# A change to a kernel

A Trainium2 kernel in raw Bass. Each change is traced through the code before it is run; then its result is given, and at the end why.

## The inputs

From the reference program:

~~~python
D_MODEL = 1024
BATCH = 1
SEQ = 512
DEPTH = 1
DEC_BATCH = 8
DEC_SEQ = 8
PAST_LEN = 4096
PAGE_SIZE = 128
EPS = 1e-6
D_FF = ((8 * D_MODEL // 3 + 127) // 128) * 128
GLA_WIDTH = D_MODEL // 2
GLA_HEADS = 4
GLA_DV = GLA_WIDTH // GLA_HEADS
GLA_DK = GLA_DV // 2
GLA_QK_WIDTH = GLA_HEADS * GLA_DK
GLA_GATE_RANK = 16
GLA_TAU = 16.0
GLA_CHUNK = 16
S5_WIDTH = D_MODEL - GLA_WIDTH
S5_P = 16
S5_GROUPS = S5_WIDTH // S5_P
S5_N = 64
S5_DT_MIN = 0.001
S5_DT_MAX = 0.1
MIX_WIDTH = GLA_WIDTH + S5_WIDTH
CROSS_HEADS = 4
CROSS_DH = D_MODEL // CROSS_HEADS
MEM_LEN = 256
IN_SIZES = (GLA_QK_WIDTH, GLA_QK_WIDTH, GLA_WIDTH, GLA_GATE_RANK, GLA_WIDTH, S5_WIDTH)
IN_WIDTH = sum(IN_SIZES)
SPLIT_POINTS = tuple(int(s) for s in np.cumsum(IN_SIZES)[:-1])
kernel_name = "hymba_gla_s5_macaron_decode_step"
~~~

The reference program's inputs, by name, type and shape:

~~~text
x_prompt: float32 [1, 512, 1024]
x_sample: float32 [8, 8, 1024]
state_gla: float32 [1, 8, 4, 64, 128]
state_s5_re: float32 [1, 8, 32, 64]
state_s5_im: float32 [1, 8, 32, 64]
cache_mem_k: float32 [1, 8, 256, 4, 256]
cache_mem_v: float32 [1, 8, 256, 4, 256]
mem_prompt: float32 [1, 256, 1024]
g_ffn1: float32 [1, 1024]
w_ffn1_gu: float32 [1, 1024, 5632]
w_ffn1_down: float32 [1, 2816, 1024]
g_mix: float32 [1, 1024]
w_in: float32 [1, 1024, 2064]
w_gla_gate: float32 [1, 16, 256]
b_gla_gate: float32 [1, 256]
g_gla_out: float32 [1, 128]
s5_lambda_re: float32 [1, 32, 64]
s5_lambda_im: float32 [1, 32, 64]
s5_log_dt: float32 [1, 32]
s5_b_re: float32 [1, 32, 64, 16]
s5_b_im: float32 [1, 32, 64, 16]
s5_c_re: float32 [1, 32, 16, 64]
s5_c_im: float32 [1, 32, 16, 64]
s5_d: float32 [1, 32, 16]
s5_w_glu: float32 [1, 32, 16, 16]
s5_b_glu: float32 [1, 32, 16]
w_out: float32 [1, 1024, 1024]
g_cross: float32 [1, 1024]
g_mem: float32 [1, 1024]
w_cq: float32 [1, 1024, 1024]
w_ckv: float32 [1, 1024, 2048]
w_co: float32 [1, 1024, 1024]
g_ffn2: float32 [1, 1024]
w_ffn2_gu: float32 [1, 1024, 5632]
w_ffn2_down: float32 [1, 2816, 1024]
g_final: float32 [1024]
~~~

## The kernel

This version passes the check below. Parts that the changes do not touch are left out, as marked.

~~~python
import math
from contextlib import ExitStack
import concourse.bass as bass
from concourse import mybir
F32 = mybir.dt.float32
F32R = mybir.dt.float32r
I32 = mybir.dt.int32
ALU = mybir.AluOpType
ACT = mybir.ActivationFunctionType
AX = mybir.AxisListType.X
P = 128
D = 1024
KD = D // P
TP, NB, BT = 512, 8, 8
TS = NB * BT
T = TP + TS
# ... lines 17 to 22 left out
H, DK, DV, RANK = 4, 64, 128, 16
# ... lines 24 to 31 left out
M = 256
CD = 256
# ... lines 34 to 38 left out
MW = 10752
C_ID, C_SCAN, C_MASK, C_CHUNK, C_BATCH = 0, P, P + T, P + T + 7 * CH, P + T + 7 * CH + C5P
C_END = C_BATCH + NB
G_FFN1, G_MIX, G_CROSS, G_FFN2, G_FINAL, G_MEM = range(6)
def hymba_kernel(nc, A, O, consts):
    with ExitStack() as ctx:
        def sb(name, shape, dt=F32):
            return ctx.enter_context(nc.sbuf_tensor(name, shape, dt))
# ... lines 47 to 50 left out
        def S(name):
            if name not in sems:
                sems[name] = ctx.enter_context(nc.semaphore(name))
            return sems[name]
        cst = sb("cst", [P, C_END])
        ident = cst[:, C_ID:C_ID + P]
# ... lines 57 to 65 left out
        Xs = alias("Xs", 2 * KD * T)
        xh = sb("xh", [P, KD, T], F32R)
        xl = sb("xl", [P, KD, T], F32R)
        Hs = alias("Hs", 2 * KD * T)
# ... lines 70 to 81 left out
        AR = sb("AR", [P, 16 * T + MW])
        PR = AR[:, 0:16 * T].rearrange("p (f t) -> p f t", t=T)
        MM = AR[:, 16 * T:16 * T + MW]
        def view(base, at, *dims):
            n = 1
            for d in dims:
                n *= d
            v = base[:, at:at + n]
            if len(dims) == 1:
                return v
            names = "abcd"[:len(dims)]
            return v.rearrange(f"p ({' '.join(names)}) -> p {' '.join(names)}",
                               **{k: d for k, d in zip(names[1:], dims[1:])})
        PS = ctx.enter_context(nc.psum_tensor("PS", [P, 8, 512], F32))
        def bank(b, *dims, at=0, rows=P):
            n = 1
            for d in dims:
                n *= d
            v = PS[0:rows, :, :].rearrange("p b n -> p (b n)")[:, b * 512 + at:b * 512 + at + n]
            if len(dims) == 1:
                return v
            names = "abcd"[:len(dims)]
            return v.rearrange(f"p ({' '.join(names)}) -> p {' '.join(names)}",
                               **{k: d for k, d in zip(names[1:], dims[1:])})
# ... lines 106 to 146 left out
        ktmp = AR[0:P5, 0:G * P5].rearrange("p (g q) -> p g q", g=G)
        nat = view(MM, 5120, 4, P)
        nat2 = view(MM, 5632, 4, P)
        x0n = view(MM, 6144, 2, P)
        x0sn = view(MM, 6400, 2, P)
        u2 = view(Xs, 0, G, C5)
        SF = Xs[:, 2304:6400]
# ... lines 154 to 157 left out
        SG = Xs[:, 6400:8704]
        XS = view(SG, 0, G, C5)
        keep5 = view(SG, 0, G, C5P)
        wglu = view(Xs, 8704, 4, P)
        zin_tmp = SF[:, 2048:4096]
        zT = view(SG, 0, 4, T)
        sig = view(Xs, 0, T)
        sog = view(Xs, 576, T)
        s1o = view(MM, 8448, 3, P)
        Snew = view(AR, 12 * T, 2, NB, DV)
        KVT = view(MM, 0, 16, M)
        KVN = view(MM, 4096, 2, 2 * D)
        mh = view(ARr, 8 * T, KD, M)
        ml = view(ARr, 16 * T + 4608, KD, M)
        mnat = view(AR, 0, 2, D)
# ... lines 173 to 185 stand in the diff
        yst = view(MM, NT * D, 3, NT)
        xin = view(MM, 0, NT, D)
        gnat = us[0:6 * KD, 0:P]
        groups = []
        def add(kind, src, nblk, K, row0, cols, **kw):
            n0 = sum(g["n"] for g in groups)
            groups.append(dict(kind=kind, src=src, n=nblk, K=K, row0=row0, cols=cols, n0=n0, **kw))
        def ffn(which):
            f0 = 0
            for i, nf in enumerate(FGROUPS):
                add("gu", A[f"w_ffn{which}_gu"], 2 * nf, KD, 0, (f0 * P, F + f0 * P, P), f0=f0 + (which - 1) * FT)
                add("down", A[f"w_ffn{which}_down"], KD, nf, f0 * P, (0, P, 2 * P),
                    norm=(1 if which == 1 else 4) if i == 2 else None, half=True)
                f0 += nf
        ffn(1)
        add("proj", A["w_in"], 8, KD, 0, (0, P, 2 * P), f0=0, first=True)
        add("proj", A["w_in"], 8, KD, 0, (D + RANK, D + RANK + P, 2 * P), f0=8)
        add("down", A["w_out"], KD, KD, 0, (0, P, 2 * P), norm=2, half=False)
        add("kv", A["w_ckv"], 16, KD, 0, (0, P, 2 * P))
        add("q", A["w_cq"], KD, KD, 0, (0, P, 2 * P))
        add("down", A["w_co"], KD, KD, 0, (0, P, 2 * P), norm=3, half=False)
        ffn(2)
        W_IN, W_OUT, KV, W_Q, W_O, FFN2 = 6, 8, 9, 10, 11, 12
        MIX = "WWWW" + 4 * "KKKW" + "KKKK"
        mix = [(groups[W_OUT if c == "W" else KV], MIX[:i].count(c)) for i, c in enumerate(MIX)]
        M0 = groups[W_OUT]["n0"]
# ... lines 212 to 215 left out
        kb_in = [S(f"kb_in{i}") for i in range(4)]
# ... lines 217 to 220 left out
        mm_done = S("mm_done")
        ps_free = S("ps_free")
# ... lines 223 to 225 left out
        ss, rt, r_ready = S("ss"), S("rt"), S("r_ready")
        g_scaled, g_act, u_scaled, hid, hid_hi, hid_lo = (S(n) for n in (
            "g_scaled", "g_act", "u_scaled", "hid", "hid_hi", "hid_lo"))
        gla_out, s5_out, kv_out = S("gla_out"), S("s5_out"), S("kv_out")
# ... lines 230 to 243 left out
        def _(e):
            def load_x(k):
                e.dma_start(xin[:, 0:4, k * P:(k + 2) * P],
                            A["x_prompt"][0, :, k * P:(k + 2) * P].rearrange("(n p) d -> p n d", p=P)).then_inc(kb_in[k // 2], 16)
            def parameters(i):
                with nc.allow_non_contiguous_dma(reason="16-column rows of w_in, small parameters"):
                    if i == 1:
                        for a in range(2):
                            e.dma_start(nat2[0:G, 0, a * 64:(a + 1) * 64], A["s5_lambda_re"][0]).then_inc(S("d_s5"), 16)
                            e.dma_start(nat2[0:G, 1, a * 64:(a + 1) * 64], A["s5_lambda_im"][0]).then_inc(S("d_s5"), 16)
                        e.dma_start(sm[:, 0, :], A["s5_log_dt"].broadcast_to([P, G])).then_inc(S("d_s5"), 16)
                    if 2 <= i <= 3:
# ... lines 256 to 259 left out
                        e.dma_start(nat[:, :, 64 * a:64 * a + 64],
                                    A[("s5_c_re", "s5_c_im")[a]][0].rearrange("(j g) p n -> (g p) j n", j=4)).then_inc(S("d_s5"), 16)
                    if i == 4:
                        e.dma_start(dd, A["s5_d"][0].rearrange("g p -> p g")).then_inc(S("d_s5"), 16)
# ... lines 264 to 267 left out
                    if i == 5:
                        e.dma_start(wzg, A["w_in"][0, :, D:D + RANK].rearrange("(k p) r -> p k r", p=P)).then_inc(S("wzg_in"), 16)
                        e.dma_start(wgate[0:RANK, :], A["w_gla_gate"][0]).then_inc(S("d_gla"), 16)
                        e.dma_start(bgate, A["b_gla_gate"][0].rearrange("(f p) -> p f", p=P)).then_inc(S("d_gla"), 16)
                        e.dma_start(ggla, A["g_gla_out"][0].rearrange("(p a) -> p a", a=1)).then_inc(S("d_gla"), 16)
                        e.dma_start(bglu, A["s5_b_glu"][0].rearrange("(j g) p -> (g p) j", j=4)).then_inc(S("glu_in"), 16)
# ... lines 274 to 282 left out
            e.dma_start(ident, consts[:, C_ID:C_ID + P]).then_inc(S("mem_in"), 16)
            e.dma_start(xin[0:TS, 4, :], A["x_sample"].rearrange("b t d -> (b t) d")).then_inc(s_x, 16)
            load_x(0)
            load(0)
            load_x(2)
            load_x(4)
            load(1)
            load_x(6)
            e.dma_start(cst[:, C_SCAN:C_BATCH], consts[:, C_SCAN:C_BATCH]).then_inc(S("cst_in"), 16)
            for a in (0, TS):
# ... lines 293 to 300 stand in the diff
                    e.wait_ge(S("zt_mm"), L5)
                    for f in range(2):
                        e.dma_start(S0[:, f, :, :], A["state_gla"][0, :, 2 * f:2 * f + 2].rearrange("b q d e -> (q d) b e")).then_inc(S("s0_in"), 16)
                    e.wait_ge(S("s1o_ok"), 1)
                    for a, nm in enumerate(("re", "im")):
                        for j in range(2):
                            e.dma_start(O[f"s5_{nm}_s"][0].rearrange("(j b) g n -> j (b g) n", j=2)[j],
                                        s1o[:, j, 64 * a:64 * a + 64]).then_inc(s5_out, 16)
                        e.dma_start(O[f"s5_{nm}_p"][0, 0], s1o[0:G, 2, 64 * a:64 * a + 64]).then_inc(s5_out, 16)
# ... lines 310 to 326 stand in the diff
                w = min(P, T - j * P)
                e.wait_ge(S("yo_a" if j % 2 else "yo_d"), j // 2 + 1)
                dst = O["y_p"][0, j * P:(j + 1) * P, :] if j < 4 else O["y_s"].rearrange("b t d -> (b t) d")
                e.dma_start(dst, yo[0:w, j, :]).then_inc(y_out, 16)
            e.wait_ge(y_out, 16 * NT)
        @block.gpsimd
        def _(e):
            e.memset(mean_d[:], 1.0 / D).then_inc(s_const, 1)
# ... lines 335 to 350 left out
            TTT, TSC = e.tensor_tensor, e.tensor_scalar
            def own(ins):
                mark(ins, "pool_own")
# ... lines 354 to 382 left out
            def s5_parameters():
# ... lines 384 to 437 left out
                for out, U, V, p_r, p_i, n, name in ((WT, Bb, BV, prr, pir, L5, "wt_ok"), (CA, cU, cV, pr, pi, L5 + 1, "ca_ok")):
# ... lines 439 to 448 left out
                    e.sem_inc(S(name), 1)
# ... lines 450 to 467 left out
                for w in (1, 2, 4, 8, 16, 32):
                    times(tc[:, :, w:2 * w], sg[:, :, w:2 * w], tc[:, :, 0:w], sg[:, :, 0:w], wide(cs, w), wide(sn, w),
                          view(AR, 0, G, w), view(AR, 2048, G, w))
                    if w < 32:
                        double()
                own(TSC(sg[64:128], sg[64:128], -1.0, None, ALU.mult))
                e.sem_inc(S("tables_ok"), 1)
# ... lines 475 to 477 left out
            e.wait_ge(mm_done, groups[W_IN]["n0"] + 2)
            e.memset(TT, 0.0).then_inc(S("tt_zero"), 1)
            e.wait_ge(mm_done, groups[W_OUT]["n0"] + 2)
# ... lines 481 to 484 left out
            e.wait_ge(ps_free, groups[W_OUT]["n0"] + 2)
            mark(TSC(PR[:, 0:2, :], PR[:, 0:2, :], DK ** -0.5, None, ALU.mult), "q_ok")
            e.wait_ge(S("scan_ok"), 1)
            mark(e.memset(XS[:, :, 0:1], 0.0), "xs_ends")
            mark(e.tensor_copy(XS[:, :, C5P:C5], x0.rearrange("p b g -> p g b")), "xs_ends")
            e.wait_ge(S("xs_ok"), 2)
            e.memset(SCp, 0.0).then_inc(S("sc_zero"), 1)
            e.memset(SCs, 0.0).then_inc(S("sc_zero"), 1)
# ... lines 493 to 506 stand in the diff
        @block.tensor
        def _(e):
            mark = Mark(e)
            def mm(out, lhsT, rhs, start=True, stop=True, **kw):
                return e.matmul(out, lhsT, rhs, start=start, stop=stop, **kw)
            def dense(n, par, K, xa, xb, width=TH, parts=2, ready=None, first_k=0, inside=None, each=None):
                e.wait_ge(w_lo, n + 3)
                e.wait_ge(ps_free, n + 1)
                last = None
                for i in range(K):
# ... lines 517 to 519 left out
                    for wi, (w, x) in enumerate(((wh, xa), (wh, xb), (wl, xa))):
                        for j in range(parts):
                            last = mm(bank(2 * par + j, width), w[:, par, k * P:(k + 1) * P],
# ... lines 523 to 528 left out
                last.then_inc(mm_done, 1)
            def dense_group(gi, xa, xb, ready=None, in_first=None, **kw):
                g = groups[gi]
# ... lines 532 to 551 left out
            e.transpose(bank(1, 6 * KD), gnat, ident[0:6 * KD, 0:6 * KD]).then_inc(S("lam_mm"), 1)
            e.wait_ge(s_x, 16)
            def turn_x(k):
                e.wait_ge(kb_in[k // 2], 16)
# ... lines 556 to 567 left out
            def s5_turn():
                e.wait_ge(S("d_s5"), 16 * 12)
                e.transpose(bank(4, G), nat2[0:G, 0, :], ident[0:G, 0:G])
                e.transpose(bank(4, G, at=G), nat2[0:G, 1, :], ident[0:G, 0:G]).then_inc(S("lam_mm"), 1)
# ... lines 572 to 619 left out
            e.wait_ge(ps_free, groups[W_OUT]["n0"] + 2)
# ... lines 621 to 670 left out
            e.transpose(bank(2, P, at=2 * P, rows=G), sm[:, 14, :], ident).then_inc(S("s1_mm"), 1)
# ... lines 672 to 809 left out
            def turn_memory(k):
                if k == 0:
                    e.wait_ge(S("mem_ok"), 2)
                    e.wait_ge(S("snew_ok"), NB)
                if k >= 2:
                    e.wait_ge(S("memx_lo"), k - 1)
                for j in range(2):
                    last = e.transpose(bank(4 + k % 2, P, at=j * P), mnat[:, j, k * P:(k + 1) * P], ident)
                last.then_inc(S("memt_mm"), 1)
            for n, (g, i) in enumerate(mix, M0):
                if g is groups[KV]:
                    dense(n, n % 2, KD, mh, ml, width=M, parts=1, ready=(S("memx_lo"), 0) if i == 0 else None)
                elif i == 0:
# ... lines 823 to 826 left out
            def turn_kv(r):
                if r >= 2:
                    e.wait_ge(S("nat_ok"), r - 1)
                for j in range(4):
                    last = e.transpose(bank(6 + r % 2, P, at=j * P), KVT[:, 4 * (r % 4) + j, (r // 4) * P:(r // 4 + 1) * P], ident)
                last.then_inc(S("nat_mm"), 1)
            n0 = groups[W_Q]["n0"]
            dense(n0, 0, KD, xh, xl, ready=(x_lo, 16), inside=(lambda: rms(2), KD - 3))
            e.wait_ge(ps_free, n0 + 2)
# ... lines 836 to 918 stand in the diff
            def turn_out(j, k0, k1):
                w = min(P, T - j * P)
                for k in range(k0, k1):
                    e.wait_ge(S("yy_ok"), k + 1)
                    last = e.transpose(bank(YB[j], P, at=k * P, rows=w), yy[:, k, j * P:j * P + w], ident)
                return last
# ... lines 925 to 928 left out
            e.wait_ge(ps_free, groups[-1]["n0"] + groups[-1]["n"] + 2)
            turn_out(2, 0, KD - 1)
            e.wait_ge(acc_ready, 8 * 5)
            for j in range(NT):
                last = mm(bank(2, 1, at=j), acc[:, j * P:(j + 1) * P], mean_d[:, 0:1])
# ... lines 934 to 940 left out
        def _(e):
            mark = Mark(e)
            def conv(n):
# ... lines 944 to 947 left out
                e.wait_ge(mm_done, n + 1)
                e.activation(wh[:, n % 2, 0:K * P], raw[:, n % 4, 0:K * P], ACT.Copy).then_inc(w_hi, 1)
# ... lines 950 to 959 left out
            def norm_in(m, i, par):
                e.wait_ge(acc_ready, i * 2 + (8 * m + par - 1))
                k = i * 2 + par
                if m < 4:
                    e.activation(chunk(xh, k), chunk(h, k), ACT.Copy,
                                 scale=gains[:, gain_of[m], bass.ds(k, 1)]).then_inc(x_hi, 1)
                e.activation(sq[:, par, :], chunk(h, k), ACT.Square).then_inc(sq_ready, 1)
                if m == 4:
                    e.activation(chunk(yy, k), chunk(h, k), ACT.Copy,
                                 scale=gains[:, G_FINAL, bass.ds(k, 1)]).then_inc(S("yy_ok"), 1)
            def rms(m):
                e.wait_ge(ss, m + 1)
                mark(e.activation(R[:], bank(4, T), ACT.Ln, bias=eps[:]), "act_own")
                e.activation(R[:], R[:], ACT.Exp, scale=-0.5).then_inc(rt, 1)
            def ffn(gi, m):
                for i in range(len(FGROUPS)):
                    g, d = groups[gi + 2 * i], groups[gi + 2 * i + 1]
                    def hidden(i, n, par, g=g):
# ... lines 978 to 980 left out
                        else:
                            e.wait_ge(hid, i + (g["f0"] + 1))
                            e.activation(chunk(yh, i), us[:], ACT.Copy).then_inc(hid_hi, 1)
                    def down(i, n, par, d=d):
                        if d["norm"] is not None:
                            e.wait_ge(ps_free, n + 3)
# ... lines 987 to 996 left out
            for k in range(KD):
                e.wait_ge(x_ev, k + 1)
                e.activation(xh[:, k, :], h[:, k, :], ACT.Copy, scale=gains[:, G_FFN1, k:k + 1]).then_inc(x_hi, 1)
# ... lines 1000 to 1007 left out
            for r in range(8):
                e.wait_ge(S("win_mm"), r + 1)
                e.activation(Win[:, 4 * r:4 * r + 4, :], bank(4 + r % 2, 4, P), ACT.Copy).then_inc(S("win_ok"), 1)
# ... lines 1011 to 1016 left out
            with nc.allow_non_contiguous_dma(reason="16 columns a row"):
                e.wait_ge(S("tt_zero"), 2)
                for gi in range(8):
                    e.dma_start(wglu[16 * gi:16 * gi + 16, :, 16 * gi:16 * gi + 16],
                                A["s5_w_glu"][0].rearrange("(j g) p q -> g p j q", j=4)[gi]).then_inc(S("glu_in"), 16)
            for s in range(0, L5, 2):
                e.wait_ge(S("ut_mm"), s + 1)
                e.activation(UT[:, :, s, :], bank(s % 4, G, P5, rows=C5), ACT.Copy).then_inc(S("ut_ok"), 1)
            for r in (1, 3):
                e.wait_ge(S("u2_mm"), r + 1)
                e.activation(u2[:, 7 * r:7 * r + 7, :], bank(r, 7, C5), ACT.Copy).then_inc(S("u2_a"), 1)
            for r in range(5):
# ... lines 1029 to 1033 left out
                for a in (0, 64):
                    e.activation(dw[64 - a:128 - a], d[a:a + 64, :, 0:C5P], ACT.Copy).then_inc(S("dw_ok"), 1)
# ... lines 1036 to 1039 left out
            for half in range(2):
                gg = slice(16 * half, 16 * half + 16)
                e.wait_ge(S("scan_ok"), 1)
                e.activation(zin[0:64, gg, :], zz[64:128, gg, :], ACT.Copy).then_inc(S("swap_a"), 1)
            e.wait_ge(S("s1_ok"), 1)
            e.wait_ge(S("swap_a"), 2)
            for r in range(8):
                e.wait_ge(S("y_mm"), r + 1)
                for t in range(2):
                    e.activation(Y2[:, 4 * t:4 * t + 4, 64 * r:64 * r + 64].rearrange("p t (g q) -> p g t q", g=4),
                                 bank(r, 4, L5, P5, rows=C5)[:, :, 4 * t:4 * t + 4, :], ACT.Gelu_apprx_tanh).then_inc(S("y_g"), 1)
            def decay(lv):
                TL = T if LEVELS[lv] <= 4 else TP
                e.wait_ge(S("rel_ok"), 2 * lv + 2)
                e.activation(E[lv % 2][:, :, 0:TL], E[lv % 2][:, :, 0:TL], ACT.Exp, scale=1.0 / TAU).then_inc(S("e_ok"), 1)
            e.wait_ge(S("ke_rel"), 2)
            e.activation(ke_rel, ke_rel, ACT.Exp, scale=1.0 / TAU).then_inc(S("ke_exp"), 1)
            decay(0)
            decay(1)
            e.activation(EB, zb, ACT.Exp, scale=1.0 / TAU).then_inc(S("eb_ok"), 1)
            for f in range(4):
# ... lines 1061 to 1063 left out
                e.activation(sig.rearrange("p (a t) -> p a t", a=2), PS[:, 2 * (f % 2):2 * (f % 2) + 2, 0:TH], ACT.Sigmoid,
                             bias=bglu[:, f:f + 1]).then_inc(S("sig_ok"), 1)
                e.wait_ge(S("so_ok"), f + 1)
                e.activation(yh[:, 4 + f, :], sog, ACT.Copy).then_inc(S("mix_hi"), 1)
            for j in range(NT):
                w = 2 * P if j < 4 else P
                e.wait_ge(S("ktok_mm"), j + 1)
                e.activation(ktok[:, j, 0:w], bank(7 - 4 * (j % 2), w), ACT.Copy).then_inc(S("ktok_ok"), 1)
# ... lines 1072 to 1086 left out
            e.activation(oroot, oroot, ACT.Exp, scale=-0.5).then_inc(S("ort"), 1)
            for hd in range(H):
                e.wait_ge(S("og_ok"), hd + 2)
                e.activation(yh[:, hd, :], og[:, hd, :], ACT.Copy).then_inc(S("mix_hi"), 1)
            e.dma_start(mnat, A["mem_prompt"][0].rearrange("(j p) d -> p j d", p=P)).then_inc(S("mem_in"), 16)
            def memory_squares():
# ... lines 1093 to 1095 left out
                e.activation(mst[:, 2:4], mst[:, 0:2], ACT.Sqrt, bias=eps[:], scale=1.0 / D).then_inc(S("mrt"), 1)
            def norm2(i, n, par):
                k = 2 * i + par
                if k == 0:
                    e.wait_ge(gla_out, 32)
                if k == 4:
                    e.wait_ge(S("snew_ok"), 2 * NB)
                    for f in range(2):
                        e.dma_start(O["gla_s"][0, :, 2 * f:2 * f + 2].rearrange("b q d e -> (q d) b e"),
                                    Snew[:, f, :, :]).then_inc(gla_out, 16)
                e.wait_ge(ps_free, n + 3)
# ... lines 1107 to 1109 left out
                if k == 2:
                    for q in range(KD):
                        e.wait_ge(S("memt_mm"), q + 1)
                        e.activation(mh[:, q, :], bank(4 + q % 2, M), ACT.Copy, scale=gains[:, G_MEM, q:q + 1]).then_inc(S("memx_hi"), 1)
            for n, (g, i) in enumerate(mix, M0):
                conv(n + 2)
                if g is groups[W_OUT]:
                    norm2(i // 2, n, i % 2)
            def keep_memory(i, n, par):
                if n == groups[W_Q]["n0"] + 2:
                    e.wait_ge(S("nat_ok"), 8)
                    for j in range(2):
                        for a, nm in enumerate(("mem_k", "mem_v")):
# ... lines 1123 to 1160 stand in the diff
            mark(e.activation(yst[:, 0, :], bank(2, NT), ACT.Ln, bias=eps[:]), "act_own")
            e.activation(yst[:, 0, :], yst[:, 0, :], ACT.Exp, scale=-0.5).then_inc(rt, 1)
            for j in (1, 3):
                e.wait_ge(S("yst_ok"), 1)
                e.wait_ge(S("y_tr"), j + 1)
                e.activation(yo[:, j, :], bank(YB[j], D), ACT.Copy, scale=yst[:, 0, j:j + 1]).then_inc(S("yo_a"), 1)
            e.wait_ge(s5_out, 16 * 6)
            e.wait_ge(gla_out, 64)
        @block.vector
        def _(e):
            mark = Mark(e)
            TTT, TSC, STT, CP = e.tensor_tensor, e.tensor_scalar, e.scalar_tensor_tensor, e.tensor_copy
            def own(ins):
                mark(ins, "dve_own")
            def conv(n):
                if n >= len(blocks):
                    return
# ... lines 1178 to 1180 left out
            def group(gi, body, hook=None, after=None):
                g = groups[gi]
                for i in range(g["n"]):
                    n = g["n0"] + i
# ... lines 1185 to 1190 left out
                    e.wait_ge(mm_done, n + 3)
# ... lines 1192 to 1216 left out
            def down(g):
                def body(i, n, par):
                    k = i * 2 + par
                    hk = chunk(h, k)
                    STT(two(hk), halves(2 * par), 0.5 if g["half"] else 1.0, two(hk), ALU.mult, ALU.add).then_inc(ps_free, 1)
                return body
            def normed(g):
                def after(i, n, par):
                    e.wait_ge(ps_free, n + 3)
# ... lines 1226 to 1229 left out
            def ffn(gi, m):
                for i in range(len(FGROUPS)):
                    g = groups[gi + 2 * i]
                    def hidden(i, n, par, g=g):
                        if par == 0:
                            TTT(two(gs[:]), halves(0), two(R[:]), ALU.mult).then_inc(g_scaled, 1)
                            e.wait_ge(g_scaled, i + (g["f0"] + 1))
                            e.sem_inc(ps_free, 1)
                        else:
                            TTT(two(us[:]), halves(2), two(R[:]), ALU.mult).then_inc(ps_free, 1)
                            e.wait_ge(ps_free, n + 3)
# ... lines 1241 to 1266 left out
            e.sem_inc(w_lo, 2)
            e.sem_inc(mm_done, 2)
            e.sem_inc(ps_free, 2)
# ... lines 1270 to 1292 left out
            def proj(f0, scales):
                def body(i, n, par):
                    f = i * 2 + (f0 + par)
                    TTT(two(chunk(PR, f)), halves(2 * par), two(R[:]), ALU.mult).then_inc(ps_free, 1)
# ... lines 1297 to 1306 left out
            for s in range(1, L5, 2):
                e.wait_ge(S("ut_mm"), s + 1)
                CP(UT[:, :, s, :], bank(s % 4, G, P5, rows=C5)).then_inc(S("ut_v"), 1)
# ... lines 1310 to 1329 left out
            for half in range(2):
                gg = slice(16 * half, 16 * half + 16)
                own(CP(zin[64:128, gg], zz[0:64, gg]))
                e.wait_ge(S("swap_a"), half + 1)
# ... lines 1334 to 1337 left out
            e.sem_inc(S("s1_ok"), 1)
# ... lines 1339 to 1381 left out
            to_end(TP, T, BT).then_inc(S("ke_rel"), 1)
# ... lines 1383 to 1387 left out
            for j in range(NT):
                w = H * DV if j < 4 else 2 * DV
                e.wait_ge(S("vtok_mm"), j + 1)
                CP(vtok[:, j, 0:w], bank(j % 2, w)).then_inc(S("vtok_ok"), 1)
# ... lines 1392 to 1441 left out
            for i, B in enumerate((4, 0, 2, 1, 3)):
                e.wait_ge(S("o_mm"), (1, 2, 3, 4, 5)[i])
                n = part_of(B).stop - part_of(B).start
                CP(o_tok[:, part_of(B), :], bank(2 if B == 4 else 4 + B, n, DV)).then_inc(S("o_sb"), 1)
# ... lines 1446 to 1454 left out
            e.wait_ge(S("rs_ok"), H)
            e.wait_ge(S("ot_mm"), 1)
            STT(og[:, :, TP:T], bank(3, H, TS), ggla[:, 0:1], PR[:, 8:12, TP:T], ALU.mult, ALU.mult).then_inc(S("og_ok"), 1)
# ... lines 1458 to 1466 left out
            def sample_states(k):
                e.wait_ge(S("kvs_mm"), 1)
                f, b0 = k // 2, (k % 2) * 4
                for b in range(b0, b0 + 4):
                    t1 = TP + b * BT + BT - 1
                    STT(Snew[:, f, b, :], S0[:, f, b, :], EB[:, f, t1:t1 + 1],
                        PS[:, 4 + 2 * f + b // 4, (b % 4) * DV:(b % 4 + 1) * DV], ALU.mult, ALU.add).then_inc(S("snew_ok"), 1)
            def memory_scale():
# ... lines 1475 to 1477 left out
                for j in range(2):
                    mark(TSC(mnat[:, j, :], mnat[:, j, :], mst[:, 2 + j:3 + j], None, ALU.mult), "mem_ok")
            for n, (g, i) in enumerate(mix, M0):
                e.wait_ge(mm_done, n + 3)
                if g is groups[KV]:
                    CP(KVT[:, i, :], bank(2 * (n % 2), M)).then_inc(ps_free, 1)
                    conv(n + 2)
                    continue
                STT(two(h[:, i, :]), halves(2 * (n % 2)), 1.0, two(h[:, i, :]), ALU.mult, ALU.add).then_inc(ps_free, 1)
# ... lines 1487 to 1489 left out
                e.wait_ge(ps_free, n + 3)
# ... lines 1491 to 1493 left out
                if i == 2:
                    for k in range(KD):
                        e.wait_ge(S("memx_hi"), k + 1)
                        STT(ml[:, k, :], bank(4 + k % 2, M), gains[:, G_MEM, k:k + 1], mh[:, k, :].bitcast(F32),
                            ALU.mult, ALU.subtract).then_inc(S("memx_lo"), 1)
            def keep_memory(i, n, par):
                if n == groups[W_Q]["n0"]:
                    for r in range(8):
# ... lines 1502 to 1559 stand in the diff
            newton(yst[:, 0, :], bank(2, NT), yst[:, 1, :], "yst_ok")
            for j in (0, 2, 4):
                w = min(P, T - j * P)
                e.wait_ge(S("y_tr"), j + 1)
                mark(TSC(yo[0:w, j, :], bank(YB[j], D, rows=w), yst[0:w, 0, j:j + 1], None, ALU.mult), "yo_d")
_INS = ["x_prompt", "x_sample", "state_gla", "state_s5_re", "state_s5_im", "cache_mem_k", "cache_mem_v", "mem_prompt",
# ... lines 1566 to 1568 left out
_OUTS = [("y_p", (1, TP, D)), ("y_s", (NB, BT, D)), ("gla_p", (1, 1, H, DK, DV)), ("s5_re_p", (1, 1, G, N5)),
         ("s5_im_p", (1, 1, G, N5)), ("mem_k", (1, 1, M, H, CD)), ("mem_v", (1, 1, M, H, CD)),
         ("gla_s", (1, NB, H, DK, DV)), ("s5_re_s", (1, NB, G, N5)), ("s5_im_s", (1, NB, G, N5))]
def constants():
# ... lines 1573 to 1576 left out
    c[:, C_SCAN:C_SCAN + T] = np.where(t < TP, t % CH, t % BT) != 0
# ... lines 1578 to 1581 left out
    c[:, C_BATCH:C_BATCH + NB] = np.arange(P)[:, None] // BT == np.arange(NB)[None, :]
    return c
def kernel(**inputs):
# ... lines 1585 to 1589 left out
    arrays, A, O = {}, {}, {}
    for name in _INS:
        a = _np.ascontiguousarray(inputs[name])
        arrays[f"in_{name}"] = a
        A[name] = nc.dram_tensor(f"in_{name}", a.shape, _mybir.dt.from_np(a.dtype), kind="ExternalInput").ap()
# ... lines 1595 to 1597 left out
    for name, shape in _OUTS:
        O[name] = nc.dram_tensor(f"out_{name}", shape, _mybir.dt.float32, kind="ExternalOutput").ap()
# ... lines 1600 to 1602 left out
~~~

## The check

Each version is built for the chip and then run in the instruction-level simulator with its race detector on. The run must end, and the outputs must be finite and agree with the reference within bounds. A version can fail by a data race, a semaphore race, a deadlock, NaN or inf, wrong values, a read of memory that it has not written, or a refusal by the build. The simulator fills memory that was never written with NaN and refuses most reads of bytes that still belong to an earlier tile.

## Change 1, to the kernel above

~~~diff
--- before.py
+++ after.py
@@ -173,13 +173,21 @@
         msq = view(Xs, 8192, D)
         qT = PR[:, 0:8, :]
         PT = view(AR, 8 * T, H, 2, TP)
-        KB = [view(Xs, 4096, 2, D), view(Xs, 6144, 2, D), view(MM, 0, 2, D), view(MM, 2048, 2, D)]
-        KBT = view(MM, 8192, KD, M)
+        KB = [view(Hs, 2048 * i, 2, D) for i in range(4)]
+        KB += [view(Xs, 4096, 2, D), view(Xs, 6144, 2, D), KB[0], KB[1]]
+        VB = [KB[2], KB[3], KB[4], KB[5], view(MM, 0, 2, D), view(MM, 2048, 2, D), view(AR, 2048, 2, D), KB[4]]
+        KBT = [[view(Hs, 8192, 2, M), view(Hs, 8704, 2, M), view(AR, 8704, 2, M), view(MM, 10240, 2, M)],
+               [view(Xs, 2048 + 512 * i, 2, M) for i in range(4)]]
         pp = view(Xs, 0, H, M)
         att = view(Xs, 1024, 16)
         os = view(Xs, 1040, 2, M)
-        qz = view(Xs, 2048, KD, NB, 4 * BT)
-        PTz = view(MM, 4096, 2, H, NB, 4 * BT)
+        attd = view(Xs, 1552, 16)
+        ppd = view(Xs, 8192, 2, M)
+        qz = view(MM, 8192, KD, NB, 4 * BT)
+        PTz = view(AR, 0, 2, H, NB, 4 * BT)
+        ROWS = dict(prompt=(1, 2, 4, 5), decode=(3, 6))
+        EXPS = dict(prompt=(4, 8, 12, 17), decode=(13, 18))
+        TURNS = dict(prompt=(1, 2, 3, 5), decode=(4, 6))
         yy = PR[:, 0:8, :]
         YB = (4, 6, 0, 4, 6)
         yo = view(MM, 0, NT, D)
@@ -293,8 +301,16 @@
                 e.dma_start(cst[a:a + TS, C_BATCH:C_END], consts[0:TS, C_BATCH:C_END]).then_inc(S("cst_in"), 16)
             load(2)
             load(3)
+            def load_cache(n):
+                if n >= 4:
+                    e.wait_ge(kb_in[n % 4], 16 * (n // 4 + 1))
+                kv_src = A["cache_mem_k" if n < NB else "cache_mem_v"][0, n % NB]
+                e.dma_start((KB + VB)[n], kv_src.rearrange("(j p) h d -> p j (h d)", p=P)).then_inc(kb_in[n % 4], 16)
             for n in range(4, groups[W_O]["n0"] + 4):
                 load(n)
+                if n > groups[W_Q]["n0"] and (n - groups[W_Q]["n0"]) % 2 and n < groups[W_O]["n0"]:
+                    e.wait_ge(mm_done, M0 + MIX.rindex("W") + 3)
+                    load_cache((n - groups[W_Q]["n0"]) // 2)
                 if n % 2:
                     parameters((n - 3) // 2)
                 if n == groups[W_OUT]["n0"] + 5:
@@ -310,17 +326,20 @@
                     e.wait_ge(S("st_ok"), 2 * NCH)
                     for f in range(2):
                         e.dma_start(O["gla_p"][0, 0, 2 * f:2 * f + 2].rearrange("q d e -> (q d) e"), Sall[:, f, NCH, :]).then_inc(gla_out, 16)
-            for n in range(2 * NB):
-                if n < 2:
+            for n in range(4, 2 * NB):
+                if n == 4:
                     e.wait_ge(mm_done, groups[W_O]["n0"] + 2)
-                elif n < 4:
+                elif n in (6, 7):
+                    e.wait_ge(S("kbt_mm"), 4 * (n - 6) + 4)
+                elif 8 <= n < 12:
+                    e.wait_ge(S("kbt_mm"), 4 * (n - 6) + 4)
+                elif n == 12:
                     e.wait_ge(S("s_mm"), 4)
-                elif n < 4 + NB:
-                    e.wait_ge(S("kbt_mm"), 2 * (n - 4) + 2)
-                else:
-                    e.wait_ge(S("pvs_mm"), n - 4 - NB + 1)
-                kv_src = A["cache_mem_k" if n < NB else "cache_mem_v"][0, n % NB]
-                e.dma_start(KB[n % 4], kv_src.rearrange("(j p) h d -> p j (h d)", p=P)).then_inc(kb_in[n % 4], 16)
+                elif n == 14:
+                    e.wait_ge(S("qz_ok"), 4)
+                elif n == 15:
+                    e.wait_ge(S("pvs_mm"), 3)
+                load_cache(n)
             for n in range(groups[W_O]["n0"] + 4, len(blocks)):
                 load(n)
             for n, j in enumerate((0, 1, 2, 3, 4)):
@@ -493,14 +512,14 @@
             e.wait_ge(S("s1_mm"), 1)
             e.memset(QM, 0.0).then_inc(S("sc_zero"), 1)
             sums(2)
-            e.wait_ge(mm_done, groups[W_O]["n0"] + 2)
-            mark(e.memset(qz, 0.0), "qz_own")
+            e.wait_ge(mm_done, groups[W_Q]["n0"] + 2)
+            own(e.memset(qz, 0.0))
             e.wait_ge(ps_free, groups[W_O]["n0"] + 2)
             for c in range(4):
                 e.tensor_copy(qz[:, :, c::4, BT * c:BT * c + BT],
                               qT[:, :, TP:T].rearrange("p f (b t) -> p f b t", b=NB)[:, :, c::4, :]).then_inc(S("qz_ok"), 1)
-            e.wait_ge(S("pv_mm"), 8)
-            e.wait_ge(kv_out, 64)
+            e.wait_ge(S("qz_ok"), 4)
+            e.wait_ge(S("s_mm"), 4)
             e.memset(PTz, 0.0).then_inc(S("ptz_zero"), 1)
             sums(3)
             sums(4)
@@ -836,83 +855,112 @@
             dense(n0 + 1, 1, KD, xh, xl, each=turn_kv)
             for i in range(2, groups[W_Q]["n"]):
                 dense(n0 + i, i % 2, KD, xh, xl)
-            e.wait_ge(ps_free, groups[W_O]["n0"] + 2)
             def prompt_scores(j):
+                if j:
+                    e.wait_ge(S("exp_ok"), EXPS["prompt"][j - 1])
+                else:
+                    e.wait_ge(ps_free, groups[W_O]["n0"] + 2)
                 for hd in range(H):
                     for f in range(2):
-                        last = mm(bank(4 * (1 - j % 2), M, at=hd * M), qT[:, 2 * hd + f, j * P:(j + 1) * P],
+                        last = mm(bank(0, M, at=hd * M), qT[:, 2 * hd + f, j * P:(j + 1) * P],
                                   KVT[:, 2 * hd + f, :], start=f == 0, stop=f == 1)
                 last.then_inc(S("s_mm"), 1)
-            prompt_scores(0)
-            for j in range(4):
-                if j < 3:
-                    if j:
-                        e.wait_ge(S("p_ok"), j)
-                    prompt_scores(j + 1)
-                e.wait_ge(S("p_ok"), j + 1)
+            def prompt_turn(j):
+                e.wait_ge(S("p_ok"), ROWS["prompt"][j])
                 if j:
-                    e.wait_ge(S("pt_ok"), j)
+                    e.wait_ge(S("pt_ok"), TURNS["prompt"][j] - 1)
                 for hd in range(H):
                     for f in range(2):
-                        last = e.transpose(bank(6, P, at=(2 * hd + f) * P), pp[:, hd, f * P:(f + 1) * P], ident)
+                        last = e.transpose(bank(2, P, at=(2 * hd + f) * P), pp[:, hd, f * P:(f + 1) * P], ident)
                 last.then_inc(S("pt_mm"), 1)
-            e.wait_ge(S("pt_ok"), 4)
-            for f in range(8):
+            def prompt_values(f):
                 if f >= 2:
                     e.wait_ge(S("pv_lo"), f - 1)
+                else:
+                    e.wait_ge(S("pt_ok"), TURNS["prompt"][3])
                 for j in range(2):
                     last = mm(bank(4 + f % 2, TP), KVN[:, j, D + f * P:D + (f + 1) * P], PT[:, f // 2, j, :],
                               start=j == 0, stop=j == 1)
                 last.then_inc(S("pv_mm"), 1)
-            def turn_keys(b, half):
-                if b:
-                    e.wait_ge(S(("kbt_a", "kbt_v")[half]), b)
-                for f in range(4 * half, 4 * half + 4):
-                    for j in range(2):
-                        last = e.transpose(bank(0, P, at=f * M + j * P), KB[b % 4][:, j, f * P:(f + 1) * P], ident)
-                last.then_inc(S("kbt_mm"), 1)
-            def turn_probs(c):
-                e.wait_ge(S("p_ok"), 5 + c)
+            def turn_keys(b):
+                e.wait_ge(kb_in[b % 4], 16 * (b // 4 + 2))
+                for hd in range(H):
+                    q = 4 * b + hd
+                    if q >= 3:
+                        e.wait_ge(S(("kbt_a", "kbt_v")[(q - 3) % 2]), (q - 3) // 2 + 1)
+                    for f in range(2):
+                        for j in range(2):
+                            at = hd * CD + f * P
+                            last = e.transpose(bank(4 + q % 3, P, at=f * M + j * P), KB[b][:, j, at:at + P], ident)
+                    last.then_inc(S("kbt_mm"), 1)
+            def decode_scores(b):
+                if b == 0:
+                    e.wait_ge(S("qz_ok"), 4)
+                e.wait_ge(S("kbt_a"), 2 * b + 2)
+                e.wait_ge(S("kbt_v"), 2 * b + 2)
+                for f in range(2):
+                    for hd in range(H):
+                        last = mm(PS[32 * hd:32 * hd + 32, 7, (b // 4) * M:(b // 4 + 1) * M], qz[:, 2 * hd + f, b, :],
+                                  KBT[b % 2][hd][:, f, :], start=(b % 4 == 0 and f == 0), stop=(b % 4 == 3 and f == 1),
+                                  skip_group_check=True)
+                last.then_inc(S("ssm_mm"), 1)
+            def decode_turn(c):
+                e.wait_ge(S("p_ok"), ROWS["decode"][c])
+                e.wait_ge(S("pt_ok"), TURNS["decode"][c] - 1)
                 for j in range(2):
-                    last = e.transpose(bank(4 + c, P, at=j * P), pp[:, c, j * P:(j + 1) * P], ident)
+                    last = e.transpose(bank(2, P, at=j * P), ppd[:, c, j * P:(j + 1) * P], ident)
                 last.then_inc(S("pt_mm"), 1)
-            e.wait_ge(S("pv_lo"), 8)
-            e.wait_ge(kb_in[0], 32)
-            turn_keys(0, 0)
-            turn_keys(0, 1)
-            e.wait_ge(S("qz_ok"), 4)
-            for b in range(NB):
-                for half in range(2):
-                    e.wait_ge(S(("kbt_a", "kbt_v")[half]), b + 1)
-                    for hd in (2 * half, 2 * half + 1):
-                        for f in range(2):
-                            last = mm(PS[32 * hd:32 * hd + 32, 6 + b // 4, 0:M], qz[:, 2 * hd + f, b, :],
-                                      KBT[:, 2 * hd + f, :], start=(b % 4 == 0 and f == 0), stop=(b % 4 == 3 and f == 1),
-                                      skip_group_check=True)
-                    last.then_inc(S("ssm_mm"), 1)
-                    if b + 1 < NB:
-                        if half == 0:
-                            e.wait_ge(kb_in[(b + 1) % 4], 16 * ((b + 1) // 4 + 2))
-                        turn_keys(b + 1, half)
-                    elif half == 0:
-                        turn_probs(0)
-            for c in range(2):
-                if c:
-                    turn_probs(1)
-                e.wait_ge(S("pt_ok"), 5 + c)
+            def decode_values(c):
+                e.wait_ge(S("pt_ok"), TURNS["decode"][c])
                 for b in range(4 * c, 4 * c + 4):
                     e.wait_ge(kb_in[b % 4], 16 * (b // 4 + 4))
-                    for hd in range(H):
-                        for j in range(2):
+                    for j in range(2):
+                        for hd in range(H):
                             last = mm(PS[32 * hd:32 * hd + 32, c, 0:CD], PTz[:, j, hd, b, :],
-                                      KB[b % 4][:, j, hd * CD:(hd + 1) * CD], start=(b % 4 == 0 and j == 0),
+                                      VB[b][:, j, hd * CD:(hd + 1) * CD], start=(b % 4 == 0 and j == 0),
                                       stop=(b % 4 == 3 and j == 1), skip_group_check=True)
                     last.then_inc(S("pvs_mm"), 1)
-            for c in range(2):
+            def decode_out_turn(c):
                 e.wait_ge(S("os_ok"), c + 1)
                 for f in range(2):
                     last = e.transpose(bank(2 + c, P, at=f * P), os[:, c, f * P:(f + 1) * P], ident)
                 last.then_inc(S("ost_mm"), 1)
+            turn_keys(0)
+            prompt_scores(0)
+            turn_keys(1)
+            decode_scores(0)
+            turn_keys(2)
+            decode_scores(1)
+            prompt_scores(1)
+            prompt_turn(0)
+            turn_keys(3)
+            decode_scores(2)
+            turn_keys(4)
+            decode_scores(3)
+            prompt_scores(2)
+            prompt_turn(1)
+            turn_keys(5)
+            decode_scores(4)
+            turn_keys(6)
+            decode_scores(5)
+            prompt_scores(3)
+            prompt_turn(2)
+            decode_turn(0)
+            turn_keys(7)
+            decode_scores(6)
+            decode_scores(7)
+            prompt_turn(3)
+            decode_values(0)
+            for f in range(4):
+                prompt_values(f)
+            decode_turn(1)
+            for f in range(4, 6):
+                prompt_values(f)
+            decode_values(1)
+            decode_out_turn(0)
+            for f in range(6, 8):
+                prompt_values(f)
+            decode_out_turn(1)
             e.wait_ge(S("pvs_lo"), 2)
             dense_group(W_O, yh, yl)
             ffn_pe(FFN2, 3)
@@ -1123,38 +1171,58 @@
                             e.dma_start(O[nm][0, 0, j * P:(j + 1) * P].rearrange("m h d -> m (h d)"),
                                         KVN[:, j, a * D:(a + 1) * D]).then_inc(kv_out, 16)
             group(W_Q, keep_memory, hook=lambda: rms(2))
-            def softmax(r, w):
-                e.wait_ge(S("mx_ok"), r + 1)
+            def softmax(r):
+                e.wait_ge(S("mx_ok"), ROWS["prompt"][r])
                 if r:
-                    e.wait_ge(S("pt_mm"), r)
+                    e.wait_ge(S("pt_mm"), TURNS["prompt"][r - 1])
                 for hd in range(H):
-                    e.activation(pp[0:w, hd, :], bank(4 * (1 - r % 2), H, M, rows=w)[:, hd, :], ACT.Exp, bias=att[0:w, 4 + hd:5 + hd],
-                                 scale=CD ** -0.5, accum_out=att[0:w, 8 + hd:9 + hd]).then_inc(S("exp_ok"), 1)
+                    e.activation(pp[:, hd, :], bank(0, H, M)[:, hd, :], ACT.Exp, bias=att[:, 4 + hd:5 + hd],
+                                 scale=CD ** -0.5, accum_out=att[:, 8 + hd:9 + hd]).then_inc(S("exp_ok"), 1)
             def softmax_decode(c):
-                e.wait_ge(S("mx_ok"), 5 + c)
-                e.activation(pp[:, c, :], bank(6 + c, M), ACT.Exp, bias=att[:, 4 + c:5 + c],
-                             scale=CD ** -0.5, accum_out=att[:, 8 + c:9 + c]).then_inc(S("exp_ok"), 1)
-            for r in range(4):
-                softmax(r, P)
-            for f in range(8):
+                e.wait_ge(S("mx_ok"), ROWS["decode"][c])
+                e.activation(ppd[:, c, :], bank(7, M, at=c * M), ACT.Exp, bias=attd[:, 4 + c:5 + c],
+                             scale=CD ** -0.5, accum_out=attd[:, 8 + c:9 + c]).then_inc(S("exp_ok"), 1)
+            def keep_keys(b):
+                if b >= 2:
+                    e.wait_ge(S("ssm_mm"), b - 1)
+                for hd in (0, 2):
+                    q = 4 * b + hd
+                    e.wait_ge(S("kbt_mm"), q + 1)
+                    e.activation(KBT[b % 2][hd].rearrange("p f m -> p (f m)"), bank(4 + q % 3, 512), ACT.Copy).then_inc(S("kbt_a"), 1)
+            def values_high(f):
+                if f == 0:
+                    e.wait_ge(S("pvs_mm"), 4)
                 e.wait_ge(S("pv_mm"), f + 1)
                 e.activation(yh[:, f, 0:TP], bank(4 + f % 2, TP), ACT.Copy).then_inc(S("pv_hi"), 1)
-            e.wait_ge(kv_out, 64)
-            for b in range(NB):
-                e.wait_ge(S("kbt_mm"), 2 * b + 1)
-                if b:
-                    e.wait_ge(S("ssm_mm"), 2 * b - 1)
-                e.activation(KBT[:, 0:4, :].rearrange("p f m -> p (f m)"), bank(0, 1024), ACT.Copy).then_inc(S("kbt_a"), 1)
-                if b == 5:
-                    softmax_decode(0)
+            e.wait_ge(gla_out, 64)
+            keep_keys(0)
+            softmax(0)
+            keep_keys(1)
+            keep_keys(2)
+            softmax(1)
+            keep_keys(3)
+            keep_keys(4)
+            softmax(2)
+            softmax_decode(0)
+            keep_keys(5)
+            keep_keys(6)
+            softmax(3)
+            keep_keys(7)
             softmax_decode(1)
-            for c in range(2):
+            for f in range(6):
+                values_high(f)
+            def decode_high(c):
                 e.wait_ge(S("ost_mm"), c + 1)
                 e.activation(yh[:, :, TP + 32 * c:TP + 32 * c + 32].rearrange("p (h f) t -> p f h t", f=2),
                              bank(2 + c, 2, H, 32), ACT.Copy).then_inc(S("pvs_hi"), 1)
+            decode_high(0)
+            values_high(6)
+            values_high(7)
+            decode_high(1)
             def norm3(i, n, par):
                 e.wait_ge(ps_free, n + 3)
                 norm_in(3, i, par)
+            e.wait_ge(kv_out, 64)
             group(W_O, norm3)
             ffn(FFN2, 3)
             e.wait_ge(ss, 5)
@@ -1502,58 +1570,88 @@
                         e.wait_ge(S("nat_mm"), r + 1)
                         mark(CP(KVN[:, r // 4, (r % 4) * 512:(r % 4 + 1) * 512], bank(6 + r % 2, 512)), "nat_ok")
             group(W_Q, proj(0, False), hook=lambda: rms(2), after=keep_memory)
-            def softmax(r, w):
+            def prompt_max(r):
                 e.wait_ge(S("s_mm"), r + 1)
-                own(e.tensor_reduce(att[0:w, 0:4], bank(4 * (1 - r % 2), H, M, rows=w), AX, ALU.max))
-                mark(TSC(att[0:w, 4:8], att[0:w, 0:4], -(CD ** -0.5), None, ALU.mult), "mx_ok")
-                e.wait_ge(S("exp_ok"), H * (r + 1))
-                own(e.reciprocal(att[0:w, 12:16], att[0:w, 8:12]))
+                own(e.tensor_reduce(att[:, 0:4], bank(0, H, M), AX, ALU.max))
+                mark(TSC(att[:, 4:8], att[:, 0:4], -(CD ** -0.5), None, ALU.mult), "mx_ok")
+            def prompt_probs(r):
+                e.wait_ge(S("exp_ok"), EXPS["prompt"][r])
+                own(e.reciprocal(att[:, 12:16], att[:, 8:12]))
                 for hd in range(H):
-                    own(TSC(pp[0:w, hd, :], pp[0:w, hd, :], att[0:w, 12 + hd:13 + hd], None, ALU.mult))
+                    own(TSC(pp[:, hd, :], pp[:, hd, :], att[:, 12 + hd:13 + hd], None, ALU.mult))
                 e.sem_inc(S("p_ok"), 1)
-                e.wait_ge(S("pt_mm"), r + 1)
-            e.wait_ge(gla_out, 64)
-            for r in range(4):
-                softmax(r, P)
-                mark(CP(PT[:, :, :, r * P:(r + 1) * P].rearrange("p h j t -> p (h j) t"), bank(6, 8, P)), "pt_ok")
-            for f in range(8):
+            def prompt_turned(r):
+                e.wait_ge(S("pt_mm"), TURNS["prompt"][r])
+                mark(CP(PT[:, :, :, r * P:(r + 1) * P].rearrange("p h j t -> p (h j) t"), bank(2, 8, P)), "pt_ok")
+            def decode_max(c):
+                e.wait_ge(S("ssm_mm"), 4 * (c + 1))
+                own(e.tensor_reduce(attd[:, c:c + 1], bank(7, M, at=c * M), AX, ALU.max))
+                mark(TSC(attd[:, 4 + c:5 + c], attd[:, c:c + 1], -(CD ** -0.5), None, ALU.mult), "mx_ok")
+            def decode_probs(c):
+                e.wait_ge(S("exp_ok"), EXPS["decode"][c])
+                own(e.reciprocal(attd[:, 12 + c:13 + c], attd[:, 8 + c:9 + c]))
+                mark(TSC(ppd[:, c, :], ppd[:, c, :], attd[:, 12 + c:13 + c], None, ALU.mult), "p_ok")
+            def decode_turned(c):
+                e.wait_ge(S("pt_mm"), TURNS["decode"][c])
+                e.wait_ge(S("ptz_zero"), 1)
+                for q in range(4):
+                    own(CP(PTz[:, :, :, 4 * c + q, BT * q:BT * q + BT], bank(2, 2, H, 4, BT)[:, :, :, q, :]))
+                e.sem_inc(S("pt_ok"), 1)
+            def keep_keys(b):
+                if b >= 2:
+                    e.wait_ge(S("ssm_mm"), b - 1)
+                for hd in (1, 3):
+                    q = 4 * b + hd
+                    e.wait_ge(S("kbt_mm"), q + 1)
+                    CP(KBT[b % 2][hd].rearrange("p f m -> p (f m)"), bank(4 + q % 3, 512)).then_inc(S("kbt_v"), 1)
+            def values_low(f):
                 e.wait_ge(S("pv_hi"), f + 1)
                 mark(TTT(yl[:, f, 0:TP], bank(4 + f % 2, TP), yh[:, f, 0:TP].bitcast(F32), ALU.subtract), "pv_lo")
-            def decode_max(c):
-                e.wait_ge(S("ssm_mm"), 8 * (c + 1))
-                own(e.tensor_reduce(att[:, c:c + 1], bank(6 + c, M), AX, ALU.max))
-                mark(TSC(att[:, 4 + c:5 + c], att[:, c:c + 1], -(CD ** -0.5), None, ALU.mult), "mx_ok")
-            def decode_probs(c):
-                e.wait_ge(S("exp_ok"), 4 * H + c + 1)
-                own(e.reciprocal(att[:, 12 + c:13 + c], att[:, 8 + c:9 + c]))
-                mark(TSC(pp[:, c, :], pp[:, c, :], att[:, 12 + c:13 + c], None, ALU.mult), "p_ok")
-            def decode_turned(c):
-                e.wait_ge(S("pt_mm"), 5 + c)
-                e.wait_ge(S("ptz_zero"), 1)
-                for q in range(4):
-                    own(CP(PTz[:, :, :, 4 * c + q, BT * q:BT * q + BT], bank(4 + c, 2, H, 4, BT)[:, :, :, q, :]))
-                e.sem_inc(S("pt_ok"), 1)
-            for b in range(NB):
-                e.wait_ge(S("kbt_mm"), 2 * b + 2)
-                if b:
-                    e.wait_ge(S("ssm_mm"), 2 * b)
-                mark(CP(KBT[:, 4:8, :].rearrange("p f m -> p (f m)"), bank(2, 1024)), "kbt_v")
-                if b == 4:
-                    decode_max(0)
-                if b == 6:
-                    decode_probs(0)
-            decode_turned(0)
-            decode_max(1)
-            decode_probs(1)
-            decode_turned(1)
-            for c in range(2):
+            def decode_out(c):
                 e.wait_ge(S("pvs_mm"), 4 * (c + 1))
                 mark(CP(os[:, c, :], bank(c, M)), "os_ok")
-            for c in range(2):
+            def decode_low(c):
                 e.wait_ge(S("pvs_hi"), c + 1)
                 tt = slice(TP + 32 * c, TP + 32 * c + 32)
                 mark(TTT(yl[:, :, tt].rearrange("p (h f) t -> p f h t", f=2), bank(2 + c, 2, H, 32),
                          yh[:, :, tt].bitcast(F32).rearrange("p (h f) t -> p f h t", f=2), ALU.subtract), "pvs_lo")
+            e.wait_ge(gla_out, 64)
+            keep_keys(0)
+            prompt_max(0)
+            keep_keys(1)
+            prompt_probs(0)
+            keep_keys(2)
+            prompt_max(1)
+            prompt_turned(0)
+            keep_keys(3)
+            prompt_probs(1)
+            keep_keys(4)
+            decode_max(0)
+            prompt_max(2)
+            prompt_turned(1)
+            keep_keys(5)
+            decode_probs(0)
+            prompt_probs(2)
+            keep_keys(6)
+            prompt_max(3)
+            prompt_turned(2)
+            decode_turned(0)
+            keep_keys(7)
+            prompt_probs(3)
+            prompt_turned(3)
+            decode_max(1)
+            decode_probs(1)
+            decode_out(0)
+            for f in range(4):
+                values_low(f)
+            decode_turned(1)
+            for f in range(4, 6):
+                values_low(f)
+            decode_out(1)
+            decode_low(0)
+            for f in range(6, 8):
+                values_low(f)
+            decode_low(1)
             down_group(W_O)
             ffn(FFN2, 3)
             e.wait_ge(rt, 5)
~~~

### Trace

1. The diff in order.
 - Buffers: `KB` moves to Hs 0..8192 plus Xs 4096..8192. `VB`, a double `KBT`, `attd`, `ppd` and tables `ROWS`, `EXPS`, `TURNS` appear. `qz` moves to MM 8192..10240 and `PTz` to AR 0..2048.
 - Sync: `load_cache(0..3)` runs inside the weight loads; 4..15 get new waits.
 - Pool: `qz` clears at `mm_done` W_Q+2, `PTz` at `s_mm` 4.
 - PE: scores in banks 0-1, turns in 2-3, keys in 4-6, decode scores in 7, all interleaved.
 - ACT and DVE: matching reordering; `kbt_v` loses its `mark`.

2. Sizes. Hs and Xs hold 16*576 = 9216 words.
 - `KBT[0]` takes Hs 8192..9216, AR 8704..9216 and MM 10240..10752, the last ending at MW.
 - `PT` is AR 4608..8704. `KVT` is MM 0..4096, `KVN` 4096..8192, then `qz`.
 - In Xs: pp 0..1024, att to 1040, os to 1552, attd to 1568, `KBT[1]` 2048..4096, KB[4] and KB[5] to 8192, ppd to 8704. No live pair overlaps by layout.

3. Does the early cache load overwrite yh/yl while W_OUT reads them? MIX has 24 letters with the last W at 19. The wait is `mm_done` >= M0+22, which block M0+19 reaches when it ends (baseline 2, plus blocks 0..M0+19). Loads come at W_Q offsets 1, 3, 5, 7, giving n = 0..3. The block awaited lies five before W_Q, so its weights are loaded already and sync does not stall on itself.

4. `kb_in` counts: `load_x` leaves 16 on each. Caches n, n+4, n+8, n+12 bring 32, 48, 64, 80. `turn_keys(0)` asks 32, (4) asks 48; `decode_values` asks 64 for b=0 and 80 for b=4. `load_cache` waits for the previous total before adding (n=4: 32, n=8: 48, n=12: 64), so only one DMA per semaphore is in flight. This is what the Trainium skill's DMA page requires, since partial counts say nothing about landed data.

5. Slot reuse.
 - n=6 over KB[0] waits `kbt_mm` 4, n=7 waits 8; each ends the turn of that key tile.
 - n=8..11 wait 12, 16, 20, 24, the ends of tiles 2..5, which are the slots of VB[0..3].
 - n=12, 13 overwrite KVT after `s_mm` 4. n=14 overwrites AR 2048..4096 of qT after `s_mm` 4 and `qz_ok` 4. n=15 waits `pvs_mm` 3, the end of VB[2] in KB[4].
 - n=4 waits `mm_done` W_O+2, so xl is spent.

6. Is yh written over live cache tiles? `values_high(0)` waits `pvs_mm` 4. By then PE has passed all key turns, all decode scores and VB[0..3]. VB[4..7] lie outside Hs. Closed by that line.

7. Pool. `PTz` lies over qT; `qz_ok` 4 and `s_mm` 4 cover the readers. `qz` is cleared after every mix block. PE block W_Q-1 needed `ps_free` of block W_Q-3, so DVE had passed every W block, sample states included. The s1o DMA source, MM 8448..8832, lies under `qz`; its printed `s5_out` wait is only at ACT's end. The old `KBT` lay over the same words, so an ordering must exist; whether it precedes this Pool write is left open here.

8. `KBT[0]`: AR 8704..8960 held Snew; ACT and DVE both wait `gla_out` 64 first. MM 10240..10752 is newly reused; its earlier owners are not printed. `KBT[1]` follows `turn_keys(1)`, after W_Q on PE, which completes matmuls in order.

9. Count tables.
 - ACT exps: prompt 0, 1, 2 give 4, 8, 12; decode 0 gives 13; prompt 3 gives 17; decode 1 gives 18. `EXPS` agrees.
 - DVE `mx_ok`: p0 p1 d0 p2 p3 d1 = 1..6. `p_ok`: same order. `ROWS` agrees.
 - PE `pt_mm` and DVE `pt_ok`: p0 p1 p2 d0 p3 d1 = 1..6. `TURNS` agrees.

10. Key turns: q uses bank 4+q%3 and waits for q-3. q=3 needs `kbt_a` 1 (q=0); q=4 needs `kbt_v` 1 (q=1); q=31 needs `kbt_a` 15 (q=28). All match even q on ACT, odd on DVE. Before q=2 touches bank 6, the last `turn_kv` copies are covered because PE's block W_Q+3 waits on DVE's block W_Q+1, placed after them.

11. Bank 7: could `decode_scores(4)` write while DVE or ACT reads rows of b 0..3? The PSUM page says TensorE writing against a reader in one bank and quadrant collides even at other columns. Its own waits, `kbt_a` 10 and `kbt_v` 10, precede `decode_max(0)`. But `turn_keys(5)` comes first on PE, and q=23 waits `kbt_a` 11. ACT issues that copy after `softmax_decode(0)`, which waits `mx_ok` 3. ACT is a FIFO, so both reads lie before. The start at b=4 clears bits, not data, and b 0..3 has stopped.

12. Other banks.
 - `prompt_scores(j)` waits the exps of j-1 on banks 0-1.
 - `decode_values(0)` enters bank 0 after `prompt_turn(3)` saw `p_ok` 5, hence exp 17. Its second half uses bank 1.
 - Turns in 2-3 wait the preceding `pt_ok`.
 - `prompt_values(0)` enters bank 4 after `decode_scores(7)` saw both copies at 16.
 - `decode_out_turn(0)` enters bank 2 after `pt_ok` 6.

13. att: `softmax(r+1)` overwrites 8:12 only after `mx_ok` of r+1, and DVE lists `prompt_probs(r)` before `prompt_max(r+1)` for r=0, 1, 2. pp is guarded by `pt_mm`. Decode has its own `attd` and `ppd`.

14. Deadlock walk.
 - First: `turn_keys(1)` hd 3 needs ACT q=4, behind `softmax(0)`, which needs `prompt_max(0)` and s_mm 1; both already issued.
 - Middle: `turn_keys(5)` hd 3 needs softmax(2), softmax_decode(0), then `keep_keys(5)` at ssm 4. s_mm 3, pt_mm 2 and ssm 4 all precede it on PE.
 - `turn_keys(7)` needs softmax(3) and `keep_keys(7)` at ssm 6, given by `decode_scores(5)`; DVE needs pt_mm 4 from `decode_turn(0)`, earlier on PE.
 - Last: `prompt_values(3)` needs pv_lo 2, and DVE does values_low 0..3 before `decode_turned(1)`; `decode_turn(1)` then serves pt_mm 6. `prompt_values(6)` needs pv_lo 5, before `decode_out(1)`. `decode_high(0)` meets ost_mm 1. No cycle.

15. KVN survives: nothing new covers MM 4096..8192 before `prompt_values` or the output DMA, and `kv_out` 64 is still waited before W_O. Dropping the earlier waits there closes cleanly.

16. Weighing: every printed order closes. The riskiest new access is bank 7 under `decode_scores(4)`, closed by q=23's `kbt_a` wait through ACT's order. What remains open is the earlier contents of MM 8192..10752 (s1o above all), where a data race would be the failure. The forecast is a pass.

Verdict before the run: it passes the check (chance of passing: 77 in 100).

### Result

The version passed the check. It also gave the right result on a Trainium2 chip.

## Why change 1 passed

A near version failed with a data race:

~~~text
RaceCondition: Single-core race (core 0)
WRITE(AR) without proper synchronization with prior op READ(AR) that updates kv_out to 32, but this WRITE only waited on kv_out >= 0. The prior op is SDMA packets on HWDGE queue of Activation (qActDynamicHW) engines 0,1,2,3,4,5,6,7,8,9,10,11,12,13,14,15 (#26 on engine 0).
Prior Instruction I-12690 : ACT DMACopy out=[dt.float32@out_mem_v_set:[[1024, 128], [1, 1024]]] in=[dt.float32@AR_set+14336:[[19968, 128], [1, 1024]]] queue=qActDynamicHW mode=Copy oob_is_err=True cce_op=AluOpType.bypass single_packet=False ant_dge_precooked=True  update:S[kv_out]+=16
[cut]
~~~

From that version to this one:

~~~diff
--- before.py
+++ after.py
@@ -1223,4 +1223,5 @@
                 e.wait_ge(ps_free, n + 3)
                 norm_in(3, i, par)
+            e.wait_ge(kv_out, 64)
             group(W_O, norm3)
             ffn(FFN2, 3)
@@ -1234,5 +1235,4 @@
             e.wait_ge(s5_out, 16 * 6)
             e.wait_ge(gla_out, 64)
-            e.wait_ge(kv_out, 64)
         @block.vector
         def _(e):
~~~

The easiest place to break is the reuse of `KVN`. The ACT queue issues four output DMAs from it, and the change removes both earlier waits for them: Pool's before `PTz` and ACT's before the key copies. The new `PTz`, at AR 0..2048, no longer covers `KVN`.

The near version put `e.wait_ge(kv_out, 64)` at the end of ACT's program. The message names a read that takes `kv_out` to 32: the second DMA, `mem_v` with j = 0. `KVN` starts at AR 9216 + 4096 = 13312, so that half starts at 14336, the printed offset. `yst = view(MM, NT * D, 3, NT)` also starts at 9216 + 5120 = 14336. The message does not name the writer; likely it is ACT's `Ln` into `yst[:, 0, :]`, which has no `kv_out` wait before it there.

Here the wait stands before `group(W_O, norm3)`, so all four reads have landed before ACT reaches that `Ln`. DVE's `newton` on `yst`, and `yo` row 4 (AR 13312..14336, over `mem_k`), follow through `rt`.

The deciding rule comes from the message, and the Trainium skill's DMA page agrees: neither a partial semaphore count nor having issued a DMA earlier shows that it is finished, so issuing the DMA earlier on ACT does not order its reads; here the full `kv_out` count does.

The trace in hindsight. The forecast was right. Step 15 decided the point the near version shows: it says `kv_out` 64 "is still waited before W_O". It does not name the later writers, `yst` and `yo`, that make the wait necessary.

The recount agrees: `EXPS`, `ROWS` and `TURNS`, `kb_in` 32 to 80, and the bank 7 order through q = 23 and `kbt_a` 11.

Step 7 left the s1o ordering open, and step 8's owners of MM 10240..10752 rested on left-out lines. The simulator pass settles that its race detector found no race there; the chip result shows right values, and does not by itself prove that order.

To carry over. When a change drops or moves a wait on an output DMA's semaphore, list every later view over the DMA's source bytes, small ones such as `yst` included, and check that the DMA is known to be finished, as by awaiting its full count, before the first write to each.
